# A change to a kernel

A Trainium2 kernel in raw Bass. Each change is traced through the code before it is run; then its result is given, and at the end why.

## The inputs

From the reference program:

~~~python
D_MODEL = 1024
BATCH = 1
SEQ = 1024
DEPTH = 1
D_MIX = D_MODEL
D_POOL = D_MIX // 2
POOL_WINDOWS = (2, 4, 8, 16)
N_POOL_GROUPS = len(POOL_WINDOWS)
POOL_GROUP = D_POOL // N_POOL_GROUPS
HEAD_DIM = 64
D_ATTN = D_MIX - D_POOL
N_HEADS = D_ATTN // HEAD_DIM
N_KV_HEADS = 2
GQA_GROUP = N_HEADS // N_KV_HEADS
D_KV = N_KV_HEADS * HEAD_DIM
WINDOW = 128
BLOCK = 128
IN_WIDTHS = (D_POOL, D_POOL, D_ATTN, D_KV, D_KV, D_ATTN)
D_IN = sum(IN_WIDTHS)
EPS = 1e-6
NEG_INF = -1e30
CHUNK = 64
Q_BLOCK = 128
H_FOX = 8
H_CHK = 8
W_FOX = H_FOX * HEAD_DIM
W_CHK = H_CHK * HEAD_DIM
LEFT_CHUNKS = 8
MAX_REL = 128
N_REL = 2 * MAX_REL + 1
N_BRANCH = 2
D_FF = 4 * D_MODEL
NEG = -1e30
N_IN = 3 * W_FOX + H_FOX + 3 * W_CHK + N_BRANCH * D_MODEL
SPLITS = tuple(np.cumsum([W_FOX, W_FOX, W_FOX, H_FOX, W_CHK, W_CHK, W_CHK]).tolist())
_drawn_inputs = setup_inputs
def setup_inputs(seed=0):
    out = dict(first_inputs(seed))
    for name, value in second_inputs(seed + 1).items():
        if name != "x":
            out[name + "_2"] = value
    return out
def setup_inputs(seed=0):
    import zlib
    import numpy as np
    out = dict(_drawn_inputs(seed))
    spreads = {}
    factors = {'attn_sinks': 5.432,
     'norm1_2': 8.0,
     'rel_bias_2': 3.264,
     'norm2_2': 3.597,
     'final_norm_2': 2.673}
    for name, (base, spread) in spreads.items():
        noise = np.random.default_rng([zlib.crc32(name.encode()), seed]).standard_normal(out[name].shape)
        drawn = base * np.exp(spread * noise) if base else spread * noise
        out[name] = __import__('jax').numpy.asarray(drawn.astype(out[name].dtype))
    for name, factor in factors.items():
        out[name] = (out[name] * factor).astype(out[name].dtype)
    return out
~~~

## The kernel

This version passes the check below. Parts that the changes do not touch are left out, as marked.

~~~python
from contextlib import ExitStack
import concourse.bass as bass
from concourse import mybir
F32 = mybir.dt.float32
F32R = mybir.dt.float32r
BF16 = mybir.dt.bfloat16
ALU = mybir.AluOpType
FN = mybir.ActivationFunctionType
AX = mybir.AxisListType
P = 128
S = 1024
D = 1024
# ... lines 13 to 28 left out
        self.at, self.total, self.emitting = {None: (None, 0)}, {}, False
# ... lines 30 to 44 left out
    def then_inc(self, sem, key, by=1):
        self.lane.book.note(sem, by, key)
        if self.inst is not None:
            self.inst.then_inc(sem.handle, by)
class Lane:
    def __init__(self, engine, book):
        self.engine, self.book, self.seen = engine, book, {}
    def wait_ge(self, sem, value):
        if sem is not None and self.seen.get(sem.name, 0) < value:
            self.seen[sem.name] = value
            self.engine.wait_ge(sem.handle, value)
# ... lines 56 to 61 left out
    def activation(self, o, a, fn, scale=1.0, bias=0.0, acc=None):
        if acc is None:
            return self.send(lambda e: e.activation(o, a, fn, bias=bias, scale=scale))
        return self.send(lambda e: e.activation(o, a, fn, bias=bias, scale=scale, accum_out=acc))
    def tensor_tensor(self, o, a, b, op):
        return self.send(lambda e: e.tensor_tensor(out=o, in0=a, in1=b, op=op))
# ... lines 68 to 71 left out
    def scalar_tensor_tensor(self, o, a, s, b, op0, op1):
        return self.send(lambda e: e.scalar_tensor_tensor(out=o, in0=a, scalar=s, in1=b, op0=op0, op1=op1))
# ... lines 74 to 96 left out
        self.name, self.loads, self.size, self.form, self.home, self.after = name, loads, size, form, home, after
        self.at = 0
class Ring:
    def __init__(self, units, rooms, note):
        self.units, self.next, self.note = units, 0, note
        self.free = [(r, None) for r in rooms]
        self.reached = {}
    def prepare(self, place, most=2):
# ... lines 105 to 124 left out
        self.bank, self.room, self.room_free, self.prepared, self.ended = {}, {}, {}, {}, {}
        self.sg, self.sg_free, self.sg_n = {}, {}, 0
# ... lines 127 to 130 left out
        self.n, self.step, self.i, self.keys = n, step, i, keys
# ... lines 132 to 144 left out
        self.slot = self.normed = None
        self.turned, self.applied = [], []
# ... lines 147 to 150 left out
        turn = Turn()
# ... lines 152 to 194 left out
class Memory:
# ... lines 196 to 216 left out
        self.stage = sb("stage", [P, 3, 1024], F32)
# ... lines 218 to 221 left out
        self.banks = [ctx.enter_context(nc.psum_tensor(f"b{i}", [P, 512], F32))[:] for i in range(8)]
# ... lines 223 to 228 left out
        self.p_dense, self.p_s, self.p_t, self.p_v = for_tensor
        self.a_w, self.a_ev, self.a_exp, self.a_hi = [sem(n) for n in ("a_w", "a_ev", "a_exp", "a_hi")]
        self.v_w, self.v_ev, self.v_sm, self.v_lo, self.v_o = [sem(n) for n in ("v_w", "v_ev", "v_sm", "v_lo", "v_o")]
        self.g_const, self.g_r, self.g_b = [sem(n) for n in ("g_const", "g_r", "g_b")]
# ... lines 233 to 242 left out
        self.X, self.Y = hl(self.XR), hl(self.YR)
# ... lines 244 to 250 left out
        self.rel, self.ext = YF[0:8, 12288:12545], YF[0:8, 13312:14080]
# ... lines 252 to 255 left out
        self.vT1 = WF[:, 1536:2048]
        self.sg = [WF[:, 4608 + i * 512:5120 + i * 512] for i in range(3)]
        self.pt1 = [WR[:, 2048 + i * 1024:3072 + i * 1024].rearrange("p (l c) -> p l c", l=2) for i in range(2)]
        self.e1 = [WF[:, i * 512:(i + 1) * 512] for i in range(3)]
        self.och1, self.tmp1 = WF[:, 4096:4352], WF[:, 4352:4608]
# ... lines 261 to 268 left out
        self.pt2 = [WR[:, 2816 + i * 1024:3840 + i * 1024].rearrange("p (l c) -> p l c", l=2) for i in range(4)]
        self.bias2 = [WF[:, 6912 + i * 1024:7936 + i * 1024] for i in range(2)]
        self.och2 = [WF[:, 8960 + i * 256:9216 + i * 256] for i in range(2)]
        self.tmp2, self.vT2 = WF[:, 9472:9728], WF[:, 9728:10240]
# ... lines 273 to 290 left out
        self.rooms = [self.ring_t[:, i, :] for i in range(3)]
        self.more = [YR[:, 8192 + i * 2048:10240 + i * 2048] for i in range(4)]
    def pair_rooms(self, n):
        base = (n % 2) * 8192
# ... lines 295 to 369 left out
def f32(ap):
    return ap.bitcast(F32)
# ... lines 372 to 379 left out
def half(h):
    return slice(h * 512, h * 512 + 512)
def block(t):
    return slice(t * P, t * P + P)
FIRST_STEPS, FIRST_QUOTA, SWA_QUOTA, SWA_TAIL = 10, 7, 4.5, 2
# ... lines 385 to 390 stand in the diff
def att_quota(slot):
    keys_of = band if slot.step.pair < 4 else causal
    total = 2 * sum(len(keys_of(i)) for i in range(NT))
    quanta = ATT_QUOTA if slot.step.pair < 7 else LAST_QUOTA
    return quanta * (len(slot.keys) + FIXED_KEYS) / (total + 16 * FIXED_KEYS)
def tensor_program(pe, m, at, note, units, swa, att):
    freed = [None] * 8
# ... lines 398 to 402 left out
    turn_count = [0]
# ... lines 404 to 406 left out
    place = ["in"]
    def turn_rows(stage, t, h, banks):
        for part in range(2):
# ... lines 410 to 413 left out
            pe.wait_ge(*at[freed[b]])
            for j in range(4):
                sent = pe.transpose(m.banks[b][:, block(j)], h[:, block(4 * part + j)], m.identf[:])
            sent.then_inc(m.p_t, ("turned", stage, t, part))
# ... lines 418 to 427 left out
        freed[b] = ("v", n, h)
# ... lines 429 to 432 left out
    def dense(name, acts, ready, h, banks, ks=range(KT), sub=""):
# ... lines 434 to 449 left out
        freed[b] = ("free", name + sub, h)
# ... lines 451 to 458 left out
        note.sg[name, h] = i
        note.sg_free[name, h] = note.sg_free.get(i)
        n = int(name[2])
        note.sg_free[i] = ("ogated", 8 * n + 4 * h + 3) if name[0] == "a" else ("mixed", POOL_ORDER.index(n), h)
# ... lines 463 to 470 left out
        freed[c] = ("gain0", c)
# ... lines 472 to 475 left out
    place[0] = ("first", 0)
    run(dense("k", m.X, x_ready[0], 0, (0, 1, 7)), {3: lambda: turn_rows("in", 4, m.ht[0], early),
                                                   7: lambda: turn_rows("in", 5, m.ht[1], early)})
    place[0] = ("first", 1)
    run(dense("v", m.X, x_ready[0], 0, (0, 1, 7)), {3: lambda: turn_rows("in", 6, m.ht[2], early),
                                                   7: lambda: turn_rows("in", 7, m.ht[3], early)})
    place[0] = ("first", 2)
# ... lines 483 to 489 left out
    def swa_fill():
# ... lines 491 to 494 left out
        for n in dense("ag0", m.X, x_ready[1], 1, (0, 1)):
            if n == 2:
                turn_v("s", m.vT1, 1)
            yield n
# ... lines 499 to 506 stand in the diff
        pe.wait_ge(*at["normed", stage, step.n])
        pe.wait_ge(*at[freed[b]])
        blocks = step.groups[g][0]
        for i, which in enumerate(blocks):
            sent = pe.transpose(m.banks[b][:, block(i)], e_block(step, which), m.identf[:])
        sent.then_inc(m.p_t, ("pturned", stage, step.n, g))
        note.bank["pturned", stage, step.n, g] = b
        note.room["pt", stage, step.n, g] = r
# ... lines 515 to 526 stand in the diff
            for l in range(2):
                sent = pe.matmul(m.banks[b][:, base + oc:base + oc + width], v_of(key), r[:, l, c0:c0 + width],
                                 g == 0 and i == 0 and l == 0, g == len(step.groups) - 1 and i == len(every) - 1 and l == 1)
        sent.then_inc(m.p_v, ("prod", stage, step.n, g))
        note.bank["o", stage, step.n] = b
    place[0] = ("swa", -1, 0)
# ... lines 533 to 535 left out
    out_at = [0]
    for t, turn in enumerate(swa):
        quota = SWA_TAIL if turn.slot is None else FIRST_QUOTA if t < 4 else SWA_QUOTA
        if turn.slot is not None:
# ... lines 540 to 543 left out
            pe.wait_ge(*at["free", f"q{p}", i // 4])
            b = SCORE_BANKS[s.n % 2]
            pe.wait_ge(*at[freed[b]])
# ... lines 547 to 553 left out
            freed[b] = ("top", "swa", s.n)
        place[0] = ("swa", t, 0)
        take(steps, credit, FILL[0] * quota)
        for step, g in turn.turned:
            def e_block(step, which):
                key, j = which
# ... lines 560 to 566 stand in the diff
            i, kv = step.n % 8, step.n // 16
            if i % 2 == 0:
# ... lines 569 to 575 stand in the diff
        take(steps, credit, FILL[2] * quota)
    place[0] = ("swa", len(swa), 0)
    run(steps)
    ring.reached["swa_done"] = [("normed", "swa", 31), ("prod", "swa", 31, 0), ("pturned", "swa", 31, 0), ("olow", "swa", 31)]
    def pool_mix(n):
        w = note.room["pw"][:, 0:1024].rearrange("p (l g d) -> p l g d", l=2, d=P)
        g = POOL_ORDER[n]
        for h in range(2):
# ... lines 584 to 587 left out
            pe.wait_ge(*at[freed[b]])
# ... lines 589 to 599 left out
        place[0] = ("pool", n, 2)
        run(dense(f"pg{g}", m.X, x_ready[0], 0, DENSE_BANKS), {4: lambda: pool_mix(n - 1)})
        place[0] = ("pool", n, 3)
# ... lines 603 to 646 left out
        place[0] = ("c", 0, i)
# ... lines 648 to 663 left out
        freed[b] = ("faT", h)
# ... lines 665 to 673 left out
        freed[b] = "faz"
# ... lines 675 to 684 left out
        freed[b] = "c columns"
    def turn_c():
# ... lines 687 to 689 left out
        pe.wait_ge(*at[freed[b]])
        pe.transpose(m.banks[b][0:64, 0:128], m.fw[1].rearrange("p h t -> p (h t)"), m.identf[:]).then_inc(m.p_t, "c turned")
        note.bank["c turned"] = b
        freed[b] = "c rows"
    place[0] = ("c", 1, 0)
    run(dense("v20", m.Y, h2_ready[1], 1, (0, 1)), {1: turn_fa, 4: lambda: turn_v(0, m.vT2, 0)})
    place[0] = ("c", 1, 1)
    run(dense("k20", m.Y, h2_ready[1], 1, (0, 1)), {4: lambda: turn_v(0, m.vT2, 1), 6: sum_forget})
    place[0] = ("c", 1, 2)
    run(dense("q20", m.Y, h2_ready[1], 1, (0, 1)), {2: turn_c})
    def att_fill():
        names = [f"{x}2{n}" for n in range(1, 8) for x in "kqv"] + ["gb0", "ga0", "gb1"]
        valued = None
        for name in names:
            for h in range(2):
                for step in dense(name, m.Y, h2_ready[h], h, (0, 1)):
                    if valued is not None and step == 3:
# ... lines 707 to 711 left out
    place[0] = ("att", -1, 0)
# ... lines 713 to 719 stand in the diff
            s = turn.slot
            n, j = s.step.pair, s.step.head
            quota = att_quota(s)
            q, k, _ = m.pair_rooms(n)
            for h in range(2):
                pe.wait_ge(*at["free", f"q2{n}", h])
                pe.wait_ge(*at["kdup", f"k2{n}", h])
            for x, ks in enumerate(s.parts):
                b = SCORE_BANKS[score_count[0] % 2]
                score_count[0] += 1
                pe.wait_ge(*at[freed[b]])
# ... lines 731 to 742 left out
        place[0] = ("att", t, 0)
        take(steps, credit, FILL[0] * quota)
        for step, g in turn.turned:
            def e_block(step, which):
                key, jj = which
                keys_of = band if step.pair < 4 else causal
# ... lines 749 to 772 stand in the diff
                                 ("oadd", "att", 63), ("ostored", 62), ("ostored", 63)]
    ring.prepare(("att", len(att), 1), 2)
    def gate(name):
        for h in range(2):
            group(name, m.Y, h2_ready[h], h)
# ... lines 778 to 785 left out
        place[0] = ("br", i, 2)
# ... lines 787 to 809 left out
        place[0] = ("up", 0, j, 0)
# ... lines 811 to 817 left out
        place[0] = ("up", 0, j, 1)
        run(dense(f"up0{j}", m.X, h3_ready[1], 1, (0, 1)))
    for c in range(8):
# ... lines 821 to 825 left out
        for t in range(NT):
            pair = DOWN_BANKS[t % 3]
# ... lines 828 to 849 left out
def scalar_program(act, m, at, note, units, swa, att):
    def split_high(place):
        for u in note.prepared.get(place, ()):
            room = note.room[u.name]
            hi, _ = parts_of(u, room)
            act.wait_ge(*at["staged", u.name])
            for key in note.room_free[u.name]:
                act.wait_ge(*at[key])
            act.activation(hi, staged(m, u), FN.Copy).then_inc(m.a_w, ("high", u.name))
    def turned_high(stage, t, dst, parts=(0, 1)):
        for part in parts:
            b = note.bank["turned", stage, t, part]
            view = dst[:, part * 8192:(part + 1) * 8192].rearrange("p (k l t) -> p k l t", k=4, l=2)
            act.wait_ge(*at["turned", stage, t, part])
            act.activation(view[:, :, 0, block(t)], m.banks[b].rearrange("p (k t) -> p k t", k=4), FN.Copy).then_inc(
                m.a_hi, ("ht high", stage, t, part))
    def evac_k(name, dst, h, room_free):
        b = note.bank[name, h]
        act.wait_ge(*at["dense", name, h])
        act.wait_ge(*at[room_free])
# ... lines 870 to 872 left out
        sent.then_inc(m.a_ev, ("k high", name, h))
    def evac_q(name, dst, h, room_free):
        b = note.bank[name, h]
        act.wait_ge(*at["dense", name, h])
        act.wait_ge(*at[room_free])
        for j in range(2):
# ... lines 879 to 889 stand in the diff
        act.wait_ge(*at[room_free])
        act.activation(dst[:, 4 * h:4 * h + 4, :, 0, :], m.banks[b].rearrange("p (t h c) -> p t h c", t=4, h=2),
                       FN.Copy).then_inc(m.a_hi, ("v high", n, h))
    def p_high(stage, step, g, rooms):
        b, r = note.bank["pturned", stage, step.n, g], rooms[note.room["pt", stage, step.n, g]]
        w = len(step.groups[g][0]) * P
        act.wait_ge(*at["pturned", stage, step.n, g])
        act.wait_ge(*at[note.room_free["pt", stage, step.n, g]])
        act.activation(r[:, 0, 0:w], m.banks[b][:, 0:w], FN.Copy).then_inc(m.a_hi, ("p high", stage, step.n, g))
    def square(stage, t, h, r, free):
        slot = {"in": 0, "c": 2, "f": 3}[stage]
        act.wait_ge(*at[("post", "out2", t) if stage == "f" else ("x row", stage, t)])
        act.wait_ge(*at[free])
        act.activation(h, r, FN.Square, acc=m.ssq[:, slot, t, 0:1]).then_inc(m.a_ev, ("square", stage, t))
    square("in", 0, m.ht[0], m.xt[0], None)
    for c in range(2):
        act.wait_ge(*at["gain", c])
        act.activation(m.gain0[:, half(c)], m.banks[c], FN.Copy).then_inc(m.a_ev, ("gain0", c))
# ... lines 908 to 917 left out
    split_high("v and q0 first")
    square("in", 6, m.ht[2], m.xt[6], ("turned", "in", 2, 1))
    square("in", 7, m.ht[3], m.xt[0], ("turned", "in", 3, 1))
    turned_high("in", 4, m.XR)
    turned_high("in", 5, m.XR)
    evac_k("k", m.k1, 0, None)
# ... lines 924 to 930 stand in the diff
    split_high(("first", 2))
    def swa_ended(place):
        for what in note.ended.get(place, ()):
            kind, name, h = what
            if kind == "vturned":
                v_high("s", h, m.v1, None)
# ... lines 937 to 943 stand in the diff
            elif name[0] == "u":
# ... lines 945 to 951 stand in the diff
        act.wait_ge(*at[note.sg_free[name, h]])
        act.activation(m.sg[i], m.banks[note.bank[name, h]], FN.Tanh, scale=0.5).then_inc(m.a_ev, ("tanh", name, h))
    def evac_u(n, g, h):
        act.wait_ge(*at["dense", f"u{g}", h])
        act.wait_ge(*at["top", "swa", 15 if n == 0 else 31])
        act.wait_ge(*at["pool mean", n - 2] if n > 1 else (None, 0))
# ... lines 958 to 963 stand in the diff
            n = P * len(s.keys)
            stats = m.st[:, s.n % 4, :, :]
            act.wait_ge(*at["shift", "swa", s.n])
            for j in range(2):
                e = m.e1[s.n % 3][:, j * 256:j * 256 + n]
# ... lines 969 to 983 stand in the diff
                b = note.bank["o", "swa", step.n]
# ... lines 985 to 987 left out
                act.wait_ge(*at["oadd", "swa", step.n - 2] if step.n > 1 else (None, 0))
# ... lines 989 to 998 stand in the diff
        act.wait_ge(*at["mix", n - 1, 1] if n else (None, 0))
        act.activation(m.pooled[:, 0, :], m.SS[(g + 1) % 2], FN.Copy).then_inc(m.a_hi, ("pooled high", n))
    def mixed_high(n, h):
        act.wait_ge(*at["mixed", n, h])
        act.activation(m.Y[POOL_SLOT[n]][:, 0, half(h)], m.ptmp[h], FN.Copy).then_inc(m.a_hi, ("mhigh", n, h))
    split_high(("pool", 0, 0))
# ... lines 1005 to 1020 left out
    def post_y(t):
# ... lines 1022 to 1024 left out
        if t > 3:
            act.wait_ge(*at["turned", "c", t - 4, 1])
# ... lines 1027 to 1077 left out
    act.activation(az, az, FN.Exp, scale=-1.0).then_inc(m.a_ev, "fz exp")
# ... lines 1079 to 1085 left out
    act.activation(az.rearrange("p h t -> p (h t)"), m.banks[note.bank["forget summed"]][:, 0:64], FN.Copy,
                   scale=-1.0).then_inc(m.a_ev, "c columns")
    evac_k("k20", k2, 1, wo_done)
    split_high(("c", 1, 1))
    act.wait_ge(*at["c turned"])
    act.activation(m.crows, m.banks[note.bank["c turned"]][0:64, 0:128], FN.Copy).then_inc(m.a_ev, "c rows")
    evac_q("q20", q2, 1, wo_done)
    split_high(("c", 1, 2))
    def att_ended(place):
        for what in note.ended.get(place, ()):
            kind, name, h = what
            if kind == "vturned":
                v_high(name, h, m.pair_rooms(name)[2], ("prod", "att", 8 * name - 9, last_group(0)) if name > 1 else wo_done)
            elif name[0] == "g":
                evac_th(name, h)
            else:
                n = int(name[2])
                q, k, v = m.pair_rooms(n)
                scored = ("score", "att", 16 * n - 17, 0) if n > 1 else wo_done
                if name[0] == "k":
                    evac_k(name, k, h, scored)
                elif name[0] == "q":
# ... lines 1108 to 1114 stand in the diff
        act.wait_ge(*at["dense", name, h])
# ... lines 1116 to 1124 left out
        act.activation(dst[:, half(h)], m.banks[note.bank[name, h]], FN.Tanh, scale=0.5).then_inc(
            m.a_ev, ("free", name, h))
    act.wait_ge(*at["turned", "c", 7, 1])
    act.wait_ge(*at["c stored"])
# ... lines 1129 to 1134 stand in the diff
            stats = m.st[:, s.n % 4, :, :]
# ... lines 1136 to 1159 stand in the diff
    def br_gate(name):
# ... lines 1161 to 1264 left out
    step = s.step
# ... lines 1266 to 1268 left out
def vector_program(dve, m, at, note, units, swa, att):
# ... lines 1270 to 1284 left out
    def mean_square(stage, slot, t, parts=1):
# ... lines 1286 to 1299 left out
    def q_low(name, dst, h, room_free):
# ... lines 1301 to 1303 left out
        for j in range(2):
            rows, other = slice(64 * j, 64 * j + 64), slice(64 - 64 * j, 128 - 64 * j)
# ... lines 1306 to 1315 left out
    def p_low(stage, step, g, rooms):
        b, r = note.bank["pturned", stage, step.n, g], rooms[note.room["pt", stage, step.n, g]]
        w = len(step.groups[g][0]) * P
        dve.wait_ge(*at["p high", stage, step.n, g])
        dve.wait_ge(*at[note.room_free["pt", stage, step.n, g]])
        dve.tensor_tensor(r[:, 1, 0:w], m.banks[b][:, 0:w], f32(r[:, 0, 0:w]), ALU.subtract).then_inc(
            m.v_lo, ("plow", stage, step.n, g))
# ... lines 1323 to 1330 left out
        for i, (c0, c1) in enumerate(halves):
# ... lines 1332 to 1368 left out
    dve.tensor_scalar(m.nsink, m.sink, -1.0, ALU.mult).then_inc(m.v_ev, "nsink")
    dve.reciprocal(m.rcount, m.ramp).then_inc(m.v_ev, "rcount")
    dve.tensor_scalar(m.pscale, m.pscale, 0.5, ALU.mult).then_inc(m.v_ev, "pscale")
    def swa_ended(t, xs):
        for x in xs:
            for kind, name, h in note.ended.get(("swa", t, x), ()):
                if kind == "vturned":
                    v_low("s", h, m.v1, None)
                elif name == "k":
                    k_low("k", m.k1, h, None)
                elif name[0] == "q":
                    p = int(name[1])
# ... lines 1381 to 1386 stand in the diff
        nj = 2 if stage == "swa" else 1
        dve.wait_ge(*at["exp", stage, s.n])
        if stage == "swa":
            dve.tensor_tensor(stats[:, 0:2, 7], stats[:, 0:2, 3], stats[:, 0:2, 6], ALU.add).then_inc(
                m.v_sm, ("with sink", s.n))
# ... lines 1392 to 1400 stand in the diff
            stats = m.st[:, s.n % 4, :, :]
# ... lines 1402 to 1410 left out
            h2 = slice(2 * (s.n // 8), 2 * (s.n // 8) + 2)
            dve.wait_ge(*at["top", "swa", s.n])
            dve.wait_ge(*at["nsink"])
            dve.scalar_tensor_tensor(stats[:, 0:2, 2], stats[:, 0:2, 0], -1.0, m.nsink[:, h2], ALU.mult, ALU.min).then_inc(
                m.v_sm, ("shift", "swa", s.n))
# ... lines 1416 to 1429 stand in the diff
            for j in range(2):
# ... lines 1431 to 1441 stand in the diff
        dve.wait_ge(*at["free", f"u{g}", 1])
# ... lines 1443 to 1453 left out
        dve.scalar_tensor_tensor(o, cur, 1.0 / w, u, ALU.mult, ALU.subtract).then_inc(m.v_ev, ("pool full", n))
        dve.wait_ge(*at["pool full", n])
        dve.wait_ge(*at["rcount"])
        dve.tensor_tensor(o[:, 0:w], cur[:, 0:w], m.rcount[:, 0:w], ALU.mult).then_inc(m.v_ev, ("pool start", n))
        dve.wait_ge(*at["pool start", n])
        dve.tensor_tensor(o[:, 0:w], o[:, 0:w], u[:, 0:w], ALU.subtract).then_inc(m.v_ev, ("pool mean", n))
    def pooled_low(n):
        g = POOL_ORDER[n]
        dve.wait_ge(*at["pooled high", n])
        dve.tensor_tensor(m.pooled[:, 1, :], m.SS[(g + 1) % 2], f32(m.pooled[:, 0, :]), ALU.subtract).then_inc(
            m.v_lo, ("pooled", n))
    def mixed(n, h):
        g = POOL_ORDER[n]
        dve.wait_ge(*at["mix", n, h])
        dve.wait_ge(*at["free", f"pg{g}", h])
# ... lines 1469 to 1578 left out
    dve.tensor_tensor(d, d, ln, ALU.add).then_inc(m.v_ev, "fz log1p")
    dve.wait_ge(*at["fz log1p"])
    dve.scalar_tensor_tensor(lf, z, 0.0, d, ALU.min, ALU.subtract).then_inc(m.v_ev, "log f")
    dve.memset(ps[:, :, 0:1], 0.0).then_inc(m.v_ev, ("forget so far", 0))
    for i in range(1, NT):
        dve.wait_ge(*at["forget so far", i - 1])
        dve.tensor_tensor(ps[:, :, i:i + 1], ps[:, :, i - 1:i], lf[:, :, i - 1:i], ALU.add).then_inc(
# ... lines 1586 to 1593 left out
    def att_ended(t, xs):
        for x in xs:
            for kind, name, h in note.ended.get(("att", t, x), ()):
                if kind == "vturned":
                    v_low(name, h, m.pair_rooms(name)[2], ("prod", "att", 8 * name - 9, last_group(0)) if name > 1 else wo_done)
                elif name[0] in "kq":
                    n = int(name[2])
                    q, k, _ = m.pair_rooms(n)
                    scored = ("score", "att", 16 * n - 17, 0) if n > 1 else wo_done
                    if name[0] == "k":
# ... lines 1604 to 1617 stand in the diff
            hc = 2 * step.pair + step.head
# ... lines 1619 to 1621 left out
            if step.before is not None:
                dve.wait_ge(*at["pturned", "att", step.before.n, len(step.before.groups) - 1])
            for x, ks in enumerate(s.parts):
                w, off = len(ks) * P, (ks[0] - s.keys[0]) * P
                b0 = (ks[0] - s.i + 4) * P if step.pair < 4 else ks[0] * P
# ... lines 1627 to 1629 left out
            dve.wait_ge(*at["top", "att", s.n, len(s.parts) - 1])
            if len(s.parts) == 1:
# ... lines 1632 to 1648 stand in the diff
    def br_gate():
# ... lines 1650 to 1654 left out
    def br_branch(i):
        rooms = m.work1 if i == 1 else m.work
        for which in (1, 0):
            for h in range(2):
# ... lines 1659 to 1663 left out
                dve.wait_ge(*at["free", f"g{'ab'[which]}{i}", h])
                dve.scalar_tensor_tensor(r, r, 1.0, m.banks[note.bank[name, h]], ALU.add, ALU.mult).then_inc(
                    m.v_ev, ("free", name, h))
                if which == 0:
                    dve.wait_ge(*at["free", name, h])
                    dve.wait_ge(*at["prod", "att", 63, last_group(0)])
                    dve.tensor_tensor(m.merged[i][:, half(h)], rooms[0][:, half(h)], rooms[1][:, half(h)], ALU.add).then_inc(
# ... lines 1671 to 1751 left out
    def row_out(t, parts):
# ... lines 1753 to 1755 left out
        for x in range(parts):
            cs = slice(x * 1024 // parts, (x + 1) * 1024 // parts)
            dve.scalar_tensor_tensor(r[:, cs], r[:, cs], m.ssq[:, 4, t, 3:4], m.g2[:, cs], ALU.mult, ALU.mult).then_inc(
# ... lines 1759 to 1765 left out
    for c in range(8):
# ... lines 1767 to 1769 left out
        for t in range(NT):
            final = c == 7 and t == NT - 1
            for x, b in enumerate(note.bank["down", c, t]):
                dve.wait_ge(*at["down", c, t, x if final else 1])
                dve.tensor_tensor(m.x2[t][:, half(x)], m.x2[t][:, half(x)], m.banks[b], ALU.add).then_inc(
                    m.v_ev, ("x2", c, t, x))
            if c == 7:
                mean_square("end", 4, t, 2 if final else 1)
# ... lines 1778 to 1784 stand in the diff
    dve.wait_ge(*at["ohalf", "swa", n])
# ... lines 1786 to 1806 stand in the diff
        s = m.ssq[:, slot, t, :]
# ... lines 1808 to 1810 left out
    def k_dup(name, dst, h):
        for j in range(2):
            rows, other = slice(64 * j, 64 * j + 64), slice(64 - 64 * j, 128 - 64 * j)
            pool.wait_ge(*(at["k low", name, h, 0] if j == 0 else at["free", name, h]))
            pool.dma_start(dst[other, j, :, half(h)], dst[rows, j, :, half(h)]).then_inc(
                m.d_k[h], ("kdup", name, h) if j else ("kdup first", name, h), 16)
    pool.memset(m.identf[:], 0.0).then_inc(m.g_const, "c0")
# ... lines 1818 to 1835 left out
    for u in note.prepared["k first"]:
        hi, lo = parts_of(u, note.room[u.name])
        pool.wait_ge(*at["high", u.name])
        pool.tensor_tensor(lo[:, 0:512], staged(m, u)[:, 0:512], f32(hi[:, 0:512]), ALU.subtract).then_inc(m.g_b, "k half")
        pool.tensor_tensor(lo[:, 512:1024], staged(m, u)[:, 512:1024], f32(hi[:, 512:1024]), ALU.subtract).then_inc(
# ... lines 1841 to 1845 left out
    for h in range(8):
        pool.tensor_scalar(m.swb[:, h, :], m.dist, -(2.0 ** -(h + 1)), ALU.mult).then_inc(
            m.g_const, "swa bias" if h == 7 else ("swa bias", h))
    pool.wait_ge(*at["turned", "in", 7, 1])
    pool.dma_start(m.rel, m.rel_bias_2[0]).then_inc(m.d_ext, "rel", 16)
    pool.wait_ge(*at["rel"])
    pool.tensor_copy(m.ext[:, 0:511], m.rel[:, 256:257].to_broadcast([8, 511])).then_inc(m.g_b, "ext far")
    pool.tensor_copy(m.ext[:, 511:767], m.back).then_inc(m.g_b, "ext near")
    pool.memset(m.ext[:, 767:768], 0.0).then_inc(m.g_b, "ext")
    pool.wait_ge(*at["ext"])
    pool.dma_start(m.ext_d, m.ext).then_inc(m.d_ext, "ext saved", 16)
    pool.wait_ge(*at["ext saved"])
# ... lines 1858 to 1868 stand in the diff
        rstd("y", 1, t)
        rstd("c", 2, t)
    def bias_mask(hc):
        r = m.bias2[hc % 2]
        pool.wait_ge(*at["band loaded", hc])
        pool.memset(r[0:64, 576:640], NEG).then_inc(m.g_b, ("bias first", hc))
        pool.memset(r[64:128, 0:64], NEG).then_inc(m.g_b, ("bias", hc))
# ... lines 1876 to 1880 left out
    for t in range(-1, len(att) + 1):
# ... lines 1882 to 1885 left out
        slot = att[t].slot if 0 <= t < len(att) else None
        if slot is not None and slot.n % 8 == 7 and slot.n // 8 + 2 < 8:
            bias_mask(slot.n // 8 + 2)
    for stage, slot in (("f", 3), ("end", 4)):
        for t in range(NT):
            rstd(stage, slot, t)
def sync_program(sp, m, at, note, units, swa, att):
# ... lines 1893 to 1901 left out
        for c0, c1, form, src in u.loads:
# ... lines 1903 to 1911 left out
        for place in places:
# ... lines 1913 to 1990 left out
    def o_store(step):
        own = slice(64 * step.head, 64 * step.head + 64)
# ... lines 1993 to 1997 left out
    for t, turn in enumerate(att):
        for step, g in (att[t - 1].applied if t > 0 else ()):
# ... lines 2000 to 2045 left out
    at = Book()
    units, swa, att = m.units(), turns_of(swa_slots()), turns_of(att_slots())
    at.begin(False)
    note = Note()
# ... lines 2050 to 2052 left out
    note = Note()
# ... lines 2054 to 2091 left out
~~~

## The check

Each version is built for the chip and then run in the instruction-level simulator with its race detector on. The run must end, and the outputs must be finite and agree with the reference within bounds. A version can fail by a data race, a semaphore race, a deadlock, NaN or inf, wrong values, a read of memory that it has not written, or a refusal by the build. The simulator fills memory that was never written with NaN and refuses most reads of bytes that still belong to an earlier tile.

## Change 1, to the kernel above

~~~diff
--- before.py
+++ after.py
@@ -385,6 +385,7 @@
 LEAD, ATT_QUOTA, LAST_QUOTA, ATT_TAIL, FIXED_KEYS = 6, 48, 37, 3, 2
 DENSE_BANKS = (0, 1, 2, 3, 4, 7)
 TURN_BANKS, SCORE_BANKS, OUT_BANKS = (5, 6), (2, 3), (4, 7)
+ATT_TURN_BANKS, ATT_OUT_BANK = (5, 6, 7), 4
 LAST_TURN_BANKS = (5, 6, 4, 7)
 NATURAL_BANKS = ((0, 1), (2, 3), (4, 7))
 DOWN_BANKS = ((2, 3), (4, 7), (5, 6))
@@ -499,8 +500,8 @@
         for name in ("q1", "ag1", "q2", "ag2", "q3", "ag3", "u3", "pg3"):
             for h in range(2):
                 yield from dense(name, m.X, x_ready[h], h, (0, 1))
-    def turn_weights(stage, step, g, e_block, rooms):
-        b = TURN_BANKS[turn_count[0] % 2]
+    def turn_weights(stage, step, g, e_block, rooms, banks):
+        b = banks[turn_count[0] % len(banks)]
         turn_count[0] += 1
         r = room_count[0] % len(rooms)
         room_count[0] += 1
@@ -515,12 +516,12 @@
         note.room_free["pt", stage, step.n, g] = note.room.get(("pt", stage, r))
         note.room["pt", stage, r] = ("prod", stage, step.n, g)
         freed[b] = ("plow", stage, step.n, g)
-    def products(stage, step, g, v_of, v_keys, rooms, base, b):
+    def products(stage, step, g, v_of, v_keys, rooms, base, b, room_free):
         pe.wait_ge(*at["plow", stage, step.n, g])
         if g == 0:
             for key in v_keys:
                 pe.wait_ge(*at[key])
-            pe.wait_ge(*at[freed[b]])
+            pe.wait_ge(*at[room_free])
         r = rooms[note.room["pt", stage, step.n, g]]
         every = step.groups[g][1]
         for i, (key, c0, width, oc) in enumerate(every):
@@ -560,7 +561,7 @@
                 i = step.n % 8
                 at_ = j * 256 + (key - max(0, i - 1)) * P
                 return m.e1[step.n % 3][:, at_:at_ + P]
-            turn_weights("swa", step, g, e_block, m.pt1)
+            turn_weights("swa", step, g, e_block, m.pt1, TURN_BANKS)
         place[0] = ("swa", t, 1)
         take(steps, credit, FILL[1] * quota)
         for step, g in turn.applied:
@@ -569,7 +570,7 @@
                 out_at[0] += 1
             b = OUT_BANKS[out_at[0] % 2]
             products("swa", step, g, lambda key: m.v1[:, key, kv, :, :].rearrange("p l c -> p (l c)"),
-                     [("v", "s", h) for h in range(i // 4 + 1)], m.pt1, (i % 2) * 256, b)
+                     [("v", "s", h) for h in range(i // 4 + 1)], m.pt1, (i % 2) * 256, b, freed[b])
             if i % 2:
                 freed[b] = ("oadd", "swa", step.n)
         place[0] = ("swa", t, 2)
@@ -713,7 +714,6 @@
     steps = att_fill()
     credit = [0.0]
     take(steps, credit, LEAD)
-    out_at = [0]
     for t, turn in enumerate(att):
         quota = ATT_TAIL
         if turn.slot is not None:
@@ -749,24 +749,22 @@
                 first = keys_of(2 * step.a)
                 c = first.index(key) if jj == 0 else len(first) + keys_of(2 * step.a + 1).index(key)
                 return m.E2[0 if step.a >= 2 else 1][:, block(c)]
-            turn_weights("att", step, g, e_block, m.pt2)
+            turn_weights("att", step, g, e_block, m.pt2, ATT_TURN_BANKS)
         place[0] = ("att", t, 1)
         take(steps, credit, FILL[1] * quota)
         for step, g in turn.applied:
-            if g == 0:
-                out_at[0] += 1
-            b = OUT_BANKS[out_at[0] % 2]
             v, j = m.pair_rooms(step.pair)[2], step.head
             products("att", step, g, lambda key: v[:, key, j, :, :].rearrange("p l c -> p (l c)"),
-                     [("v", step.pair, h) for h in range(2)], m.pt2, 0, b)
+                     [("v", step.pair, h) for h in range(2)], m.pt2, (step.n % 2) * 256, ATT_OUT_BANK,
+                     ("oadd", "att", step.n - 2) if step.n > 1 else freed[ATT_OUT_BANK])
             if g == len(step.groups) - 1:
-                freed[b] = ("oadd", "att", step.n)
                 if step.n == 55:
                     ring.reached["v6_done"] = [("prod", "att", 55, g)]
         place[0] = ("att", t, 2)
         take(steps, credit, FILL[2] * quota)
         if turn.slot is None or turn.slot.step.pair == 7:
             ring.prepare(place[0], 1)
+    freed[ATT_OUT_BANK] = ("oadd", "att", 63)
     place[0] = ("att", len(att), 0)
     run(steps)
     ring.reached["att7_done"] = [("score", "att", 127, 0), ("prod", "att", 63, last_group(0)), ("normed", "att", 63),
@@ -879,11 +877,11 @@
             rows = slice(64 * j, 64 * j + 64)
             sent = act.activation(dst[rows, j, half(h)], m.banks[b][rows, :], FN.Copy, scale=0.125)
         sent.then_inc(m.a_ev, ("q high", name, h))
-    def evac_v(name, vT, h, room_free):
+    def evac_v(name, vT, h, room_free, scale=1.0):
         b = note.bank[name, h]
         act.wait_ge(*at["dense", name, h])
         act.wait_ge(*at[room_free])
-        act.activation(vT, m.banks[b], FN.Copy).then_inc(m.a_ev, ("free", name, h))
+        act.activation(vT, m.banks[b], FN.Copy, scale=scale).then_inc(m.a_ev, ("free", name, h))
     def v_high(n, h, dst, room_free):
         b = note.bank["vturned", n, h]
         act.wait_ge(*at["vturned", n, h])
@@ -924,7 +922,7 @@
     split_high(("first", 0))
     turned_high("in", 6, m.XR)
     turned_high("in", 7, m.XR)
-    evac_v("v", m.vT1, 0, None)
+    evac_v("v", m.vT1, 0, None, 0.5)
     split_high(("first", 1))
     v_high("s", 0, m.v1, None)
     evac_q("q0", m.q1[0], 0, ("h", "in", 6))
@@ -937,7 +935,7 @@
             elif name == "k":
                 evac_k("k", m.k1, h, None)
             elif name == "v":
-                evac_v("v", m.vT1, h, ("vturned", "s", 0))
+                evac_v("v", m.vT1, h, ("vturned", "s", 0), 0.5)
             elif name[0] == "q":
                 p = int(name[1])
                 evac_q(name, m.q1[p % 2], h, ("score", "swa", 8 * p - 9) if p > 1 else ("h", "in", 6))
@@ -945,7 +943,14 @@
                 evac_u(0, 3, h)
             else:
                 evac_gate(name, h)
-        split_high(place)
+    def swa_split(t):
+        for x in range(3):
+            split_high(("swa", t, x))
+    def out_high(n):
+        c = slice((n % 8 - 1) * P, (n % 8 + 1) * P)
+        act.wait_ge(*at["ogated", n])
+        act.wait_ge(*at["ext saved"])
+        act.activation(m.Y[4 + n // 8][:, 0, c], m.och1, FN.Copy).then_inc(m.a_hi, ("ohigh", n))
     def evac_gate(name, h):
         i = note.sg[name, h]
         act.wait_ge(*at["dense", name, h])
@@ -958,6 +963,7 @@
         act.activation(m.U[n % 2][:, half(h)], m.banks[note.bank[f"u{g}", h]], FN.Copy).then_inc(
             m.a_ev, ("free", f"u{g}", h))
     swa_ended(("swa", -1, 0))
+    swa_split(-1)
     for t, turn in enumerate(swa):
         if turn.slot is not None:
             s = turn.slot
@@ -969,15 +975,12 @@
                 act.activation(e, e, FN.Exp, bias=stats[:, j, 2:3], acc=stats[:, j, 3:4])
             act.wait_ge(*at["sink shift", s.n])
             act.activation(stats[:, 0:2, 6], stats[:, 0:2, 5], FN.Exp).then_inc(m.a_exp, ("exp", "swa", s.n))
+        for step, g in turn.turned:
+            p_high("swa", step, g, m.pt1)
+        swa_ended(("swa", t, 0))
         for step, g in (swa[t - 2].applied if t > 1 else ()):
             if step.n % 2:
-                c = slice((step.n % 8 - 1) * P, (step.n % 8 + 1) * P)
-                act.wait_ge(*at["ogated", step.n])
-                act.wait_ge(*at["ext saved"])
-                act.activation(m.Y[4 + step.n // 8][:, 0, c], m.och1, FN.Copy).then_inc(m.a_hi, ("ohigh", step.n))
-        swa_ended(("swa", t, 0))
-        for step, g in turn.turned:
-            p_high("swa", step, g, m.pt1)
+                out_high(step.n)
         swa_ended(("swa", t, 1))
         for step, g in turn.applied:
             if step.n % 2:
@@ -989,10 +992,10 @@
                 act.activation(tm[0:64], o4[64:128, :, 0, :], FN.Copy)
                 act.activation(tm[64:128], o4[0:64, :, 1, :], FN.Copy).then_inc(m.a_ev, ("ohalf", "swa", step.n))
         swa_ended(("swa", t, 2))
-    n = 31
-    act.wait_ge(*at["ogated", n])
-    act.activation(m.Y[7][:, 0, 6 * P:8 * P], m.och1, FN.Copy).then_inc(m.a_hi, ("ohigh", n))
+        swa_split(t)
+    out_high(31)
     swa_ended(("swa", len(swa), 0))
+    swa_split(len(swa))
     def pooled_high(n):
         g = POOL_ORDER[n]
         act.wait_ge(*at["pool mean", n])
@@ -1108,7 +1111,9 @@
                     evac_q(name, q, h, scored)
                 else:
                     evac_v(name, m.vT2, h, ("vturned", n - 1, 1) if h == 0 else ("vturned", n, 0))
-        split_high(place)
+    def att_split(t):
+        for x in range(3):
+            split_high(("att", t, x))
     def evac_th(name, h):
         which, i = (0 if name[1] == "a" else 1), int(name[2])
         dst = m.work1[which] if i == 1 else m.work[which]
@@ -1129,6 +1134,7 @@
     for t in (5, 6, 7):
         act.wait_ge(*at["x1 stored", t])
     att_ended(("att", -1, 0))
+    att_split(-1)
     for t, turn in enumerate(att):
         if turn.slot is not None:
             s = turn.slot
@@ -1136,24 +1142,26 @@
             e = score_room(m, s)
             act.wait_ge(*at["shift", "att", s.n])
             act.activation(e, e, FN.Exp, bias=stats[:, 0, 2:3], acc=stats[:, 0, 3:4]).then_inc(m.a_exp, ("exp", "att", s.n))
-        att_ended(("att", t, 0))
         for step, g in turn.turned:
             p_high("att", step, g, m.pt2)
         if turn.slot is not None:
             act.wait_ge(*at["one over", "att", s.n])
             act.activation(e, e, FN.Copy, scale=stats[:, 0, 4:5]).then_inc(
                 m.a_exp, ("normed", "att", s.step.n) if s.i % 2 else ("normed first", s.step.n))
+        att_ended(("att", t, 0))
         att_ended(("att", t, 1))
         for step, g in turn.applied:
             if g == len(step.groups) - 1:
                 own, other = slice(64 * step.head, 64 * step.head + 64), slice(64 - 64 * step.head, 128 - 64 * step.head)
                 act.wait_ge(*at["prod", "att", step.n, g])
                 act.wait_ge(*at["oadd", "att", step.n - 1] if step.n else (None, 0))
-                act.activation(m.tmp2[own, :], m.banks[note.bank["o", "att", step.n]][other, 0:256], FN.Copy).then_inc(
+                c0 = (step.n % 2) * 256
+                act.activation(m.tmp2[own, :], m.banks[ATT_OUT_BANK][other, c0:c0 + 256], FN.Copy).then_inc(
                     m.a_ev, ("ohalf", "att", step.n))
         att_ended(("att", t, 2))
+        att_split(t)
     att_ended(("att", len(att), 0))
-    split_high(("att", len(att), 1))
+    att_split(len(att))
     count = [0]
     def br_prep(i, x):
         split_high(("br", i, x))
@@ -1381,6 +1389,8 @@
                     q_low(name, m.q1[p % 2], h, ("score", "swa", 8 * p - 9) if p > 1 else ("h", "in", 6))
                 elif name[0] in "ap":
                     gate_of(name, h)
+    def swa_split(t):
+        for x in range(3):
             split_low(("swa", t, x))
     def one_over(stage, s, total):
         stats = m.st[:, s.n % 4, :, :]
@@ -1392,9 +1402,8 @@
             dve.wait_ge(*at["with sink", s.n])
         dve.reciprocal(stats[:, 0:nj, 4], stats[:, 0:nj, total]).then_inc(m.v_sm, ("one over", stage, s.n))
     swa_ended(-1, (0, 1, 2))
+    swa_split(-1)
     for t, turn in enumerate(swa):
-        for step, g in turn.applied:
-            p_low("swa", step, g, m.pt1)
         if turn.slot is not None:
             s = turn.slot
             n = P * len(s.keys)
@@ -1416,14 +1425,8 @@
             dve.wait_ge(*at["shift", "swa", s.n])
             dve.tensor_tensor(stats[:, 0:2, 5], stats[:, 0:2, 2], m.sink[:, h2], ALU.add).then_inc(
                 m.v_sm, ("sink shift", s.n))
-        for step, g in (swa[t - 3].applied if t > 2 else ()):
-            if step.n % 2:
-                swa_out_low(dve, m, at, step.n)
-        for step, g in (swa[t - 1].applied if t > 0 else ()):
-            if step.n % 2:
-                swa_out(dve, m, at, note, step.n)
-        if t:
-            swa_ended(t - 1, (0,))
+        for step, g in turn.applied:
+            p_low("swa", step, g, m.pt1)
         if turn.slot is not None:
             one_over("swa", s, 7)
             dve.wait_ge(*at["one over", "swa", s.n])
@@ -1431,11 +1434,17 @@
                 e = m.e1[s.n % 3][:, j * 256:j * 256 + n]
                 sent = dve.tensor_scalar(e, e, stats[:, j, 4:5], ALU.mult)
             sent.then_inc(m.v_sm, ("normed", "swa", s.n))
+        for step, g in (swa[t - 1].applied if t > 0 else ()):
+            if step.n % 2:
+                swa_out(dve, m, at, note, step.n)
         if t:
-            swa_ended(t - 1, (1, 2))
-    swa_out_low(dve, m, at, 31)
+            swa_ended(t - 1, (0, 1, 2))
+        if t > 1:
+            swa_split(t - 2)
     swa_ended(len(swa) - 1, (0, 1, 2))
     swa_ended(len(swa), (0, 1, 2))
+    for t in (len(swa) - 2, len(swa) - 1, len(swa)):
+        swa_split(t)
     def pool_mean(n):
         g = POOL_ORDER[n]
         u, w = m.U[n % 2], 2 << g
@@ -1604,14 +1613,15 @@
                         k_low(name, k, h, scored)
                     else:
                         q_low(name, q, h, scored)
+    def att_split(t):
+        for x in range(3):
             split_low(("att", t, x))
     dve.wait_ge(*at["turned", "c", 7, 1])
     for t in (5, 6, 7):
         dve.wait_ge(*at["x1 stored", t])
     att_ended(-1, (0, 1, 2))
+    att_split(-1)
     for t, turn in enumerate(att):
-        for step, g in turn.applied:
-            p_low("att", step, g, m.pt2)
         if turn.slot is not None:
             s = turn.slot
             step = s.step
@@ -1632,17 +1642,22 @@
                 dve.tensor_scalar(stats[:, 0, 2:3], stats[:, 0, 0:1], -1.0, ALU.mult).then_inc(m.v_sm, ("shift", "att", s.n))
             else:
                 dve.negative_max(stats[:, 0, 2:3], stats[:, 0, 0:2]).then_inc(m.v_sm, ("shift", "att", s.n))
+        for step, g in turn.applied:
+            p_low("att", step, g, m.pt2)
+        if turn.slot is not None:
+            one_over("att", s, 3)
         for step, g in (att[t - 1].applied if t > 0 else ()):
             if g == len(step.groups) - 1:
-                att_out(dve, m, at, note, step)
+                att_out(dve, m, at, step)
         if t:
-            att_ended(t - 1, (0,))
-        if turn.slot is not None:
-            one_over("att", s, 3)
-        if t:
-            att_ended(t - 1, (1, 2))
+            att_ended(t - 1, (0, 1, 2))
+        if t > 1:
+            att_split(t - 2)
     att_ended(len(att) - 1, (0, 1, 2))
+    att_split(len(att) - 2)
+    att_split(len(att) - 1)
     att_ended(len(att), (0, 1, 2))
+    att_split(len(att))
     count = [0]
     def br_prep(x):
         split_low(("br", count[0], x))
@@ -1778,7 +1793,6 @@
                 row_out(t, 2 if final else 1)
             split_low(("down", c, t))
 def swa_out(dve, m, at, note, n):
-    p, i = n // 8, n % 8
     o4 = m.banks[note.bank["o", "swa", n]].rearrange("p (s h t) -> p s h t", s=2, h=2)
     oc = m.och1.rearrange("p (s t) -> p s t", s=2)
     tm = m.tmp1.rearrange("p (s t) -> p s t", s=2)
@@ -1786,21 +1800,12 @@
     dve.wait_ge(*at["olow", "swa", n - 2] if n > 1 else (None, 0))
     dve.tensor_tensor(oc[0:64], o4[0:64, :, 0, :], tm[0:64], ALU.add)
     dve.tensor_tensor(oc[64:128], o4[64:128, :, 1, :], tm[64:128], ALU.add).then_inc(m.v_o, ("oadd", "swa", n))
-    c0 = (i % 4 - 1) * P
-    dve.wait_ge(*at["oadd", "swa", n])
-    dve.wait_ge(*at["free", f"ag{p}", i // 4])
-    dve.scalar_tensor_tensor(m.och1, m.och1, 0.5, m.sg[note.sg[f"ag{p}", i // 4]][:, c0:c0 + 256], ALU.mult,
-                             ALU.mult).then_inc(m.v_o, ("ogated", n))
-def swa_out_low(dve, m, at, n):
-    y, c = m.Y[4 + n // 8], slice((n % 8 - 1) * P, (n % 8 + 1) * P)
-    dve.wait_ge(*at["ohigh", n])
-    dve.tensor_tensor(y[:, 1, c], m.och1, f32(y[:, 0, c]), ALU.subtract).then_inc(m.v_o, ("olow", "swa", n))
-def att_out(dve, m, at, note, step):
+def att_out(dve, m, at, step):
     own = slice(64 * step.head, 64 * step.head + 64)
-    r = m.och2[step.n % 2]
+    r, c0 = m.och2[step.n % 2], (step.n % 2) * 256
     dve.wait_ge(*at["ohalf", "att", step.n])
     dve.wait_ge(*at["ostored", step.n - 2] if step.n > 1 else (None, 0))
-    dve.tensor_tensor(r[own, :], m.banks[note.bank["o", "att", step.n]][own, 0:256], m.tmp2[own, :], ALU.add).then_inc(
+    dve.tensor_tensor(r[own, :], m.banks[ATT_OUT_BANK][own, c0:c0 + 256], m.tmp2[own, :], ALU.add).then_inc(
         m.v_o, ("oadd", "att", step.n))
 def gpsimd_program(pool, m, at, note, units, swa, att):
     def rstd(stage, slot, t):
@@ -1858,11 +1863,24 @@
     for h in range(8):
         pool.dma_start(m.band_d[h, :, 0:768], m.ext_d[h:h + 1, :].partition_broadcast(P)).then_inc(
             m.d_ext, "band" if h == 7 else ("band", h), 16)
+    def swa_gate(n):
+        p, i = n // 8, n % 8
+        c0 = (i % 4 - 1) * P
+        pool.wait_ge(*at["oadd", "swa", n])
+        pool.wait_ge(*at["free", f"ag{p}", i // 4])
+        pool.tensor_tensor(m.och1, m.och1, m.sg[note.sg[f"ag{p}", i // 4]][:, c0:c0 + 256], ALU.mult).then_inc(
+            m.g_b, ("ogated", n))
+        y, c = m.Y[4 + p], slice((i - 1) * P, (i + 1) * P)
+        pool.wait_ge(*at["ohigh", n])
+        pool.tensor_tensor(y[:, 1, c], m.och1, f32(y[:, 0, c]), ALU.subtract).then_inc(m.g_b, ("olow", "swa", n))
     for t in range(-1, len(swa) + 1):
         for x in range(3):
             for kind, name, h in note.ended.get(("swa", t, x), ()):
                 if (kind, name) == ("dense", "k"):
                     k_dup("k", m.k1, h)
+        for step, g in (swa[t - 1].applied if 0 < t <= len(swa) else ()):
+            if step.n % 2:
+                swa_gate(step.n)
     for stage, slot, t in (("y", 1, 0), ("y", 1, 1), ("c", 2, 0), ("y", 1, 2), ("c", 2, 1), ("c", 2, 2)):
         rstd(stage, slot, t)
     for t in range(3, NT):
~~~

### Trace

1. Hunks in order.
- Constants: `ATT_TURN_BANKS = (5, 6, 7)` and `ATT_OUT_BANK = 4`.
- `turn_weights` takes its banks as an argument. `products` takes `room_free` as an argument.
- The swa callers pass the old values. The att callers rotate three transpose banks and put every output in bank 4, at columns `(step.n % 2) * 256`.
- `evac_v` gains a scale, 0.5 for the first layer.
- ScalarE: splits move to the end of a turn, `out_high` is factored out, and `p_high` moves earlier. `ohalf` of att reads bank 4 at c0.
- VectorE: `p_low` moves behind the shift, splits lag by two turns, and the gate and low part of the swa output are removed.
- GpSimd: `swa_gate` writes `och1` and `Y[4 + p]` and increments `g_b`.

2. The 0.5. The removed line was `scalar_tensor_tensor(m.och1, m.och1, 0.5, m.sg...)`, and the new gate is a plain product. Both evacuations of "v" now pass 0.5, and both halves are transposed from `vT1`. The output is linear in v and 0.5 is a power of two, so the value is unchanged.

3. `swa_gate` operands. `och1`, `sg` and `Y` are SBUF, which GpSimd may use. The subtraction into a low part has the same form as the existing "k half" on that engine. The PSUM reads stay with `swa_out` on VectorE.

4. `och1` hand-over, n = 1, 3, 5.
- VectorE's oadd 1 increments `v_o`. Pool waits for it, multiplies, and signals ogated 1.
- ScalarE copies and signals ohigh 1. Pool waits for that and signals olow 1.
- oadd 3 waits for `("olow", "swa", 1)`.
- The last is n = 31: `out_high(31)` stands after the loop, and the pool loop includes t = len(swa), covering `applied` of len(swa)-1. Every hand-over has a semaphore.
- `sg` is freed by ("ogated", ...), now a Pool count, and still after the read.

5. Can the Pool gate close a cycle with `k_dup`?
- Pool's turn t runs `k_dup` for turn t, then the gate for a step applied in t-1.
- `k_dup` of turn t needs VectorE's `swa_ended(t)` in its iteration t+1, behind `swa_out` of a step n applied in t. That waits for olow n-2, whose step was applied by t-2, which Pool does in turn t-1 or earlier.
- ScalarE's `out_high` in turn t serves steps applied in t-2, gated in Pool's turn t-1.
- No cycle appears.

6. The moved `p_low` of att. VectorE now does top and shift of slot t first. `top` has `dve.wait_ge(*at["pturned", "att", step.before.n, ...])`. If that transposition were in TensorE turn t and needed a bank freed by a `plow` of the same turn, the order would lock. `E2` has two rooms, chosen by `step.a >= 2`. `turns_of` and the assignment of `before` are left out, so this cannot be shown either way. Three transpose banks loosen it, and no printed line produces the cycle.

7. ScalarE's att turn: exp, `p_high` of the turned groups, then a wait for "one over". VectorE reaches one over after `p_low` of applied groups, which need a `p high`. Those groups must already be transposed; TensorE's turn transposes before it applies. If applied groups were turned one turn earlier, their p_high is already issued. No cycle is visible.

8. Splits lag. `split_low` for turn t now runs in VectorE turn t+2. A unit prepared in turn t and needed in t+1 would hang. `Ring.prepare` is left out; the ring has three rooms and swa feeds about 4.5 quanta per turn, so a unit of two eight-step halves lasts several turns. Nothing printed shows a need so early.

9. Accumulation in bank 4. Step 0 takes columns 0-255, step 1 256-511, step 2 0-255. The start flag is set only at `g == 0 and i == 0 and l == 0`. It clears the written bits of the whole bank, including the other half. Step n-1's groups precede step n's in TensorE order, so no partial sum loses its bits, and the cleared half keeps its data. Steps 0 and 1 both wait for the old `freed[4]`; step 2 waits for oadd 0; step 63 for oadd 61. Values and bytes agree.

10. Is bank 4 ever written while another engine reads it?
- Readers of step n-1: ScalarE `act.activation(m.tmp2[own, :], m.banks[ATT_OUT_BANK][other, c0:c0 + 256], ...)`, after prod n-1; then VectorE's add from the same bank.
- Writer: products of step n, which wait for plow (n, 0), the v keys, and `("oadd", "att", step.n - 2)`. oadd n-1 is not waited for.
- Before, `OUT_BANKS` alternated 4 and 7, so successive steps lay in different banks.

11. Does another chain order them? Take n = 20, with the last group of 19 applied in turn t-1 and group 0 of 20 in turn t.
- VectorE's turn t does `p_low` of `turn.applied` (step 20) first, and only afterwards `att_out` for `att[t - 1].applied` (step 19). So plow (20, 0) precedes oadd 19 in VectorE's queue.
- The p high behind plow (20, 0), if turned in t-1, stands on ScalarE before ohalf 19, which is near the end of ScalarE's turn t-1. The transpose waits only for "normed" and a `plow`, and score banks wait for "top"; both kinds come before att_out of turn t.
- If 19's end and 20's start share a turn, the order is looser still.
- No printed wait puts ohalf 19 or oadd 19 before TensorE's writes of step 20.

12. Does the different column half excuse it? The Trainium skill's PSUM page says that collisions go by bank and 32-partition quadrant, not by address, and that a TensorE write against a ScalarE or VectorE read at disjoint columns of one bank still collides. The product fills 128 partitions (`p l c` flattened), so all quadrants are shared. Swa does not have this: its two halves are both written before either is read, and `freed[b]` is oadd of the odd step.

13. `freed[ATT_OUT_BANK] = ("oadd", "att", 63)` after the loop covers the later users of bank 4. Bank 7 carries its last `plow`. These close.

14. Weighing. Gate, scale, `och1` and accumulation hold. The unseen schedule leaves a small chance of deadlock. The fault that the printed lines do show is bank 4: TensorE may write step n in one half while ScalarE and VectorE read step n-1 in the other, from step 1 on. The forecast is a PSUM bank conflict; the uncertainty is whether the check judges by bank or only by bytes, since the bytes themselves are ordered.

Verdict before the run: it fails with a data race (chance of passing: 40 in 100).

### Result

The version failed with a data race.

~~~text
PsumBankConflict: PSUM bank conflict (core 0): PE WRITE(b4) and the earlier Activation READ(b4) both use PSUM bank 4, partitions 64-95, and nothing orders them: the earlier instruction is Activation instruction #375 and engine PE is only synchronized with Activation instructions through #373.
Prior Instruction I-11203 : ACT Activation wait:S[p_v]>=35 out=[dt.float32@Wf_set+9472:[[10240, 64], [1, 256]]] in=[dt.float32@b4_set+32768:[[512, 64], [1, 256]], 0, 1, 0] func=ActivationFunctionType.Copy  update:S[a_ev]++1
Current Instruction I-2376 :  PE Matmult wait:S[v_lo]>=76 out=[dt.float32@b4_set+256:[[512, 128], [1, 256]]] in=[dt.float32r@Wr_set+5888:[[10240, 128], [1, 256]], dt.float32r@Xr_set+6144:[[16384, 128], [1, 128]]] start_tensor_calc=True stop_tensor_calc=False tile_size=(128, 128) tile_position=(0, 0) 
~~~

## Trying a fix

Steps 10 to 12 found it: Activation #375 reads columns 0-255 of b4, an even step's ohalf, while PE writes b4+256, an odd step's product. PE is synchronized with Activation only through #373. Each product must wait for the immediately preceding step's oadd, which also follows its ohalf.

~~~diff
--- before.py
+++ after.py
@@ -757,5 +757,5 @@
             products("att", step, g, lambda key: v[:, key, j, :, :].rearrange("p l c -> p (l c)"),
                      [("v", step.pair, h) for h in range(2)], m.pt2, (step.n % 2) * 256, ATT_OUT_BANK,
-                     ("oadd", "att", step.n - 2) if step.n > 1 else freed[ATT_OUT_BANK])
+                     ("oadd", "att", step.n - 1) if step.n else freed[ATT_OUT_BANK])
             if g == len(step.groups) - 1:
                 if step.n == 55:
~~~

oadd n-1 follows ohalf n-1, so waiting for it orders both reads of bank 4 before step n's first write, and three transpose banks remain. VectorE reaches that oadd in its turn t if step n-1 ended in turn t-1. The risk is a deadlock if the left-out schedule ends one step and starts the next in one turn, because that oadd stands behind the next slot's top. Two turns per step make this unlikely; later lagged splits may still hide a fault. Chance of passing: 70 in 100.

The patched version passed the check.

The pass confirms that waiting for `oadd` n-1 removes the conflict without a deadlock in the simulator; it was not run on a chip. It cures the fault and gives up the overlap of step n's products with step n-1's reads. "Each product must wait" is too wide: the wait stands under `if g == 0:`, and separate banks would also do. "Two turns per step" was a guess at the left-out `turns_of`.

## Why change 1 failed

The deciding rule, same bank and quadrant whatever the columns, comes from the Trainium skill's PSUM page, and the message applies it. Before the change, `OUT_BANKS` alternated banks 4 and 7, so the wait for `oadd` n-2 guarded the bank's own last user. That page measured a TensorE write against ScalarE reads raising `PSUM_COLLISION`, with wrong data read, so on a chip the result is at risk when the two overlap in time.

The trace in hindsight. The forecast was right. Steps 10 to 12 decided it, and they hold. Steps 5, 7 and 11 rest on the left-out `turns_of`; step 11's "if turned in t-1" matters, since a later `p_high` would follow `ohalf` on ScalarE. The message supports that condition. Step 8 leans on the left-out `Ring.prepare`. The result settles step 14's doubt whether the check judges by bank or by bytes: by bank. The patched version keeps the lagged splits, the three transpose banks and `swa_gate`, so the deadlock doubts of steps 5 to 8 did not come true in its simulator run.

To carry over. When alternating PSUM banks are merged into halves of one bank, check that each write of one half and each read of the other half by another engine are ordered, whichever comes first, since the Trainium skill's PSUM page counts collisions by bank and quadrant, not by column.
